# A change to a kernel

A Trainium2 kernel in raw Bass. Each change is traced through the code before it is run; then its result is given, and at the end why.

## The inputs

From the reference program:

~~~python
D_MODEL = 1024
BATCH = 1
SEQ = 512
DEPTH = 1
DEC_BATCH = 8
DEC_SEQ = 8
PAST_LEN = 4096
PAGE_SIZE = 128
RET_H = 4
RET_DK = 64
RET_DV = 128
DN_H = 4
DN_DK = 128
DN_DV = 128
CONV_W = 4
CHUNK = 64
ROPE_BASE = 10000.0
N_GROUPS = 4
EXPERTS_PER_GROUP = 4
N_EXPERTS = N_GROUPS * EXPERTS_PER_GROUP
TOP_K = 2
D_EXPERT = 256
PLE_DIM = 256
EPS = 1e-6
RET_QK = RET_H * RET_DK
RET_VW = RET_H * RET_DV
DN_QK = DN_H * DN_DK
DN_VW = DN_H * DN_DV
DN_CONV_CH = 2 * DN_QK + DN_VW
IN_WIDTHS = (RET_QK, RET_QK, RET_VW, RET_VW, DN_CONV_CH, DN_VW, DN_H, DN_H, D_MODEL, D_MODEL)
IN_COLS = sum(IN_WIDTHS)
kernel_name = "hybrid_retention_gdn_hmoe_step"
~~~

The reference program's inputs, by name, type and shape:

~~~text
x_prompt: float32 [1, 512, 1024]
x_sample: float32 [8, 8, 1024]
p_prompt: float32 [1, 1, 512, 256]
p_sample: float32 [1, 8, 8, 256]
state_ret: float32 [1, 8, 4, 64, 128]
state_dn: float32 [1, 8, 4, 128, 128]
state_conv: float32 [1, 8, 3, 1536]
norm_mix: float32 [1, 1024]
w_in: float32 [1, 1024, 5640]
conv_w: float32 [1, 4, 1536]
dn_a_log: float32 [1, 4]
dn_dt_bias: float32 [1, 4]
dn_norm: float32 [1, 128]
w_ret_up: float32 [1, 512, 1024]
w_dn_up: float32 [1, 512, 1024]
w_out: float32 [1, 1024, 1024]
norm_ffn: float32 [1, 1024]
w_router_group: float32 [1, 1024, 4]
b_router_group: float32 [1, 4]
w_router_expert: float32 [1, 1024, 16]
b_router_expert: float32 [1, 16]
w_gate_up: float32 [1, 16, 1024, 512]
w_down: float32 [1, 16, 256, 1024]
norm_ple: float32 [1, 1024]
w_ple_gate: float32 [1, 1024, 1024]
w_ple_proj: float32 [1, 256, 1024]
norm_final: float32 [1024]
~~~

## The kernel

This version passes the check below. Parts that the changes do not touch are left out, as marked.

~~~python
from contextlib import ExitStack
import numpy as np
import concourse.bass as bass
from concourse import mybir
F32 = mybir.dt.float32
U32 = mybir.dt.uint32
ALU = mybir.AluOpType
ACT = mybir.ActivationFunctionType
AX = mybir.AxisListType
P = 128
D = 1024
KD = D // P
# ... lines 13 to 19 left out
NCONV = 12
# ... lines 21 to 34 left out
PG_PRODUCTS = [(name, 0) for name in ("p1", "p2", "p5", "p6", "p3", "p7")] + [("p1", 1), ("p4", 0)] + \
              [(name, 1) for name in ("p2", "p5", "p6", "p3", "p7")] + [("tail", 0), ("tail", 1), ("p4", 1)]
MM_AT = {s: i + 1 for i, s in enumerate(PG_PRODUCTS)}
KEPT = {(name, q): 6 + 3 * q + i for q in range(2) for i, name in enumerate(["p1", "p5", "p6"])}
# ... lines 39 to 67 left out
def constant_tables():
# ... lines 69 to 81 left out
    c["low"] = (p[:, None] > p[None, :]).astype(f)
# ... lines 83 to 86 left out
        c[f"lev{s}"] = ((r // (2 * s) == l // (2 * s)) & ((r // s) % 2 == 0) & ((l // s) % 2 == 1)).astype(f)
    c["lev1t"] = np.tile(c["lev1"][:64].T, (2, 1))
    c["ident2"] = np.tile(np.eye(64, dtype=f), (2, 1))
    g = np.array(GAMMA, np.float64)
    i = p[None, None, :] - p[:, None, None]
    c["rdec"] = np.where(i >= 0, g[None, :, None] ** np.maximum(i, 0), 0.0).astype(f).reshape(P, -1)
    c["rdec_s"] = pad(np.where(same[:, None, :], c["rdec"].reshape(P, H, P)[:64, :, :64], 0.0).reshape(64, -1))
    g2 = g.reshape(2, 2).T.repeat(RDK, 0)
    c["rq"] = (0.125 * g2[:, :, None] ** (p[None, None, :] + 1)).astype(f).reshape(P, -1)
    c["rq_s"] = (0.125 * g2[:, :, None] ** (p[None, None, :64] % LS + 1)).astype(f).reshape(P, -1)
    c["rk"] = (g[None, :] ** (P - 1 - p[:, None])).astype(f)
    c["rk_s"] = pad(g[None, :] ** (LS - 1 - p[:64, None] % LS))
    c["rstep"] = (g2 ** P).astype(f)
    c["rstep_s"] = (g2 ** LS).astype(f)
    half = RDK // 2
    inv = (f(1.0) / (f(10000.0) ** (np.arange(half, dtype=f) / f(half)))).astype(f)
    pos = np.zeros((NT, P), f)
    for t in range(4):
        pos[t] = t * P + p
    pos[4, :64] = PAST + p[:64] % LS
    ang = (pos[:, :, None] * inv).astype(f).astype(np.float64)
    cos, sin = np.cos(ang), np.sin(ang)
    c["cos"] = cos.transpose(1, 0, 2).astype(f).reshape(P, -1)
    c["sin"] = np.stack([-sin, sin], 2).transpose(1, 0, 2, 3).astype(f).reshape(P, -1)
    c["row"] = pad((p[:64, None] // LS) % 4 == np.arange(4)[None, :])
    c["slot0"] = np.broadcast_to(CAP * np.arange(NEXP, dtype=f), (P, NEXP)).copy()
    earlier = np.arange(4)[None, :] < np.arange(4)[:, None]
    c["tie"] = np.broadcast_to(np.where(earlier, -np.finfo(f).tiny, 0.0).astype(f).reshape(1, 16), (P, 16)).copy()
    c["token"] = (p[:, None] + P * np.arange(NT)[None, :]).astype(f)
    return c
def const_layout():
    at, off = {}, 0
    for k, v in constant_tables().items():
        at[k] = (off, v.shape[1])
        off += v.shape[1]
    return at, off
def place(n):
    return 2 if n == len(CHUNKS) - 1 else n % 2
def landed(n):
    return 16 if place(n) == 2 else 16 * ((n + 1) // 2)
CHUNKS = ["qk", "v", "dq", "dk", "dv", "rg", "dz", "ga0", "ga1", "upr", "gb0", "gb1", "upd", "wo0", "wo1"]
def schedule():
    s = [("tk", k) for k in range(6)] + [("ss",), ("tk", 6), ("xr",)] + [("tmq", t) for t in range(4)]
    s += [("fS", 0, 0), ("fS", 0, 1), ("tmq", 4)]
    for t in range(NT):
        s += [("tmv", t)]
        if t >= 2: s += [("rO", t - 2), ("rU", t - 2)]
        if t < 4: s += [("rTq", t), ("rTk", t)]
        if t: s += [("rS", t - 1)]
# ... lines 136 to 159 stand in the diff
        on = [t for t in range(NT) if v in levels(t)]
        s += [("lA", v, t) for t in on if v < 64] + [("lY", v, t) for t in on]
        s += {2: [f(7, "p4"), ("rgs", 2), ("sw", 7, 1)], 4: [("rgs", 3)]}.get(v, [])
        for t in on:
            if v != levels(t)[-1]: s += [("lX", v, t)]
            if not by_blocks(v, t): s += [("lT", v, t)]
    s += sums(8) + [("gV", 0), ("gk", 0)]
    for t in range(NT):
        s += [("gV", t + 1), ("gk", t + 1)] if t + 1 < NT else []
        s += [("gW", t), ("gU", t), ("gq", t)]
    s += [("q2",)]
    dz = lambda g, name: [f(g, name)]
    s += [("sO", 0), ("sU", 0)] + dz(8, "p1") + dz(8, "p2") + [("sD", 1)] + dz(8, "p5") + [("sDs",)] + dz(8, "p6") + [("sO", 1), ("sU", 1)]
    s += dz(8, "p3") + [("sO4",)] + sums(9) + dz(8, "p7") + [("sD", 2), ("sw", 8, 0)] + dz(8, "p4") + [("sO", 2), ("sU", 2)] + dz(9, "p1") + dz(9, "p2")
    s += [("sw", 8, 1), ("sD", 3), ("sOt",)] + dz(9, "p5") + [("sUs", 0), ("sO", 3), ("sU", 3)] + dz(9, "p6") + [("sUs", 1)] + dz(9, "p3")
    s += [("wS", 0, 0), ("wS", 0, 1), ("sUs", 2)] + dz(9, "p7") + [("sw", 9, 0), ("sUs", 3)] + dz(9, "p4") + [("sw", 9, 1)]
    def fast_group(g):
        early = {3: [("nl", "oN")]}.get(g, [])
        late = [("oN",)] if g == 1 else []
        done = {2: [("nr", "oN")]}.get(g, [])
        sent = {2: [("ns", "oN")]}.get(g, [])
        nq = [[("nq", "oN", m)] if g == 1 else [] for m in range(H)]
        nxt = [[("wS", g + 1, i)] if g % 4 < 3 else [("wU", g // 4, 0, i)] for i in range(2)]
        rows = {1: [("uT", 0, 0), ("uT", 0, 1)], 2: [("uT", 0, 2), ("uT", 0, 3)], 6: [("uT", 1, i) for i in range(4)]}.get(g, [])
        return (early + [("wx", g, 0)] + done + nq[0] + [("wy", g, 1)] + nq[1] + [("wx", g, 2)] + nq[2] + [("wy", g, 3)] + nq[3] + sent
                + [("wy", g, 4)] + nxt[0]
                + [("wy", g, 5)] + late + rows + nxt[1] + [("wy", g, 6)])
    def fast_pair(r, q):
        nxt = [[("wU", r, 1, i)] if q == 0 else [("wS", 4, i)] if r == 0 else [] for i in range(2)]
        out = []
        for x in range(2):
            for j in range(7):
                out += [("ux" if j == 0 else "uy", r, q, x, j)]
                out += {4: nxt[x]}.get(j, [])
                if r == j == 0:
                    out += [("nf", "oN", 2 * q + x)]
        return out
    def wo_pair(p, early):
        out = []
        for j in range(7):
            out += early[j] + [("sx", p, j)]
            out += {1: [("sxp", p, 0), ("wo", 2 * p, 0)] + [("sxS", 1, i) for i in range(3) if p == 0], 3: [("sxu", p), ("sxp", p, 1)],
                    4: [("wo", 2 * p + 1, 1), ("sxp", p, 2)], 5: [("wo", 2 * p + 1, 0)], 6: [("wo", 2 * p, 1)]}.get(j, [])
        return out
    for r in range(2):
        for g in range(4 * r, 4 * r + 4):
            s += fast_group(g)
        s += fast_pair(r, 0) + fast_pair(r, 1)
    warm = lambda name, widths: [("warm", name + str(i), w) for i, w in enumerate(widths)]
# ... lines 209 to 226 left out
PAIR = {"ab", "tmv", "rS", "rO", "rN", "oN", "sUs", "wo"}
# ... lines 228 to 230 left out
GROUP = {"fa", "fd"}
NCG = NCONV // 2
# ... lines 233 to 235 left out
SINGLE = {"abT", "rt", "rtT", "cnt", "rTq", "rTk", "rO4", "rOt", "rU", "rUs", "gG", "gC", "gs", "gK", "gQ", "gA", "lY", "lX", "lT", "gV", "gk", "gW", "gU",
          "sD", "sDs", "sO", "sO4", "sOt", "sU", "x2a", "x2b", "x2c", "rank", "warm"}
CHUNK_OF = {"tmq": lambda s: 0, "tmv": lambda s: 1, "fa": lambda s: 2 + s[1] // 2, "fd": lambda s: 2 + s[1] // 2,
            "wx": lambda s: (7, 8, 10, 11)[s[1] // 2], "wy": lambda s: (7, 8, 10, 11)[s[1] // 2], "ux": lambda s: (9, 12)[s[1]], "uy": lambda s: (9, 12)[s[1]],
            "wo": lambda s: 13 + s[2]}
ACT_EVAC = {"ss", "tmq", "tmv", "rTk", "rO", "sO", "rO4", "rOt", "sO4", "sOt", "fa", "nS", "rN", "oN", "gs", "ab", "x2a", "x2b", "rt", "gA", "lY", "gW", "gU",
            "wx", "ux", "pp"}
DVE_EVAC = {"fd", "xr", "abT", "rTq", "rS", "rU", "rUs", "gC", "gG", "gK", "gQ", "lX", "lT", "gV", "gk", "sD", "sDs", "sU", "sUs", "wo", "wy", "uy",
# ... lines 244 to 250 left out
class Plan:
    def __init__(self):
        self.steps = schedule()
        self.evac, evacs = {}, {}
        self.order, self.mm, self.buf, self.before, self.chunk_last = {}, {}, {}, {}, {}
        count, nmm, nsingle, last, held = {}, 0, 1, {}, {}
        age = lambda b: self.mm.get(last.get(("half", b)), 0)
        for s in self.steps:
# ... lines 259 to 261 left out
            if k in PAIR or k in SINGLE or k in OWN or k in FAST or k in GROUP or k == "nS":
# ... lines 263 to 278 left out
            if k in GROUP:
                nmm += 1
                self.mm[s] = nmm
                if s[2] == "p1":
                    a = 0 if s[1] >= 8 or age(0) < age(3) else 3
                    held[s[1]] = {"p1": a, "p6": a, "p7": a, "p4": a, "p2": 1}
                    held[s[1]].update({name: 1 if s[1] >= 8 else 2 for name in ("p5", "p3")})
# ... lines 286 to 313 left out
def build(nc, a, o):
# ... lines 315 to 321 left out
    with ExitStack() as ctx:
# ... lines 323 to 325 left out
        def sem(name):
            if name not in sems:
                sems[name] = ctx.enter_context(nc.semaphore(name))
            return sems[name]
# ... lines 330 to 383 left out
        nrow = {"rN": [view(at, TOK) for at in (slot(24), slot(24) + TOK, slot(24) + 2 * TOK, slot(12))],
# ... lines 385 to 445 left out
        abT = rr[1]
# ... lines 447 to 550 left out
        def group_out(g, i):
            if g < NCG:
# ... lines 553 to 556 left out
        def second_half_of(g, i):
            out = group_out(g, i)
            if g >= NCG:
# ... lines 560 to 563 left out
        def kept(g, name):
            if name == "p1":
                return first_half(g, 0)
            i = 0 if name == "p6" else 1
            return rr[0][:, HALF * i:HALF * i + HALF] if g < NCG else group_out(g, i)[:, HALF:TOK]
# ... lines 569 to 593 left out
            return pair[plan.buf[s]][:, :, 0:HALF]
        def halves(s, n, w):
            return pair[plan.buf[s]][0:n, :, 0:2 * w].rearrange("p c (h w) -> p c h w", h=2)
        def by_half(ap):
            return ap.rearrange("p (h c) w -> p c h w", c=2)
        def heads(s, n, w):
            return single[plan.buf[s]][0:n, 0:H * w].rearrange("p (h w) -> p h w", h=H)
        def tri(t):
            return C("tri") if t < 4 else C("tri_s", 64)
        def bc(ap, n, a_, w):
            return ap.unsqueeze(2).broadcast_to([n, a_, w])
        def bh(ap, n, w):
            return ap.unsqueeze(1).broadcast_to([n, H, w])
        s_mm = sem("mm_done")
        def ev(kind):
            return sem(evac_sem(kind))
        def mm_wait(eng, s):
            eng.wait_ge(s_mm, plan.mm[s])
        def ev_wait(eng, s):
            eng.wait_ge(ev(s[0]), plan.evac[s])
        block = ctx.enter_context(nc.Block())
        @block.sync
        def _(sp):
            for i, (lo, hi) in enumerate(HEADK):
                sp.dma_start(uT[:, lo:hi, :], a["xT"][:, lo:hi, :]).then_inc(sem(f"ld_x{i}"), 16)
                sp.dma_start(ring[0][:, 512 * lo:512 * hi], a["w_qk"][:, 512 * lo:512 * hi]).then_inc(sem(f"ld_qk{i}"), 16)
                if i == 2:
                    sp.dma_start(const[:, 0:HEAD], a["const"][:, 0:HEAD]).then_inc(sem("ld_head"), 16)
            def store_decay():
                ev_wait(sp, ("gG",))
                sp.dma_start(g_rows[0, 0:H * LP].rearrange("(r c) -> r c", r=16), grow[0:16, :]).then_inc(sem("g_stored"), 16)
                sp.dma_start(g_rows[0, H * LP:].rearrange("(r c) -> r c", r=H), grow[32:36, 0:64]).then_inc(sem("g_stored"), 16)
            def load_decay():
                sp.wait_ge(sem("g_stored"), 32)
                sp.wait_ge(sem("ret_free"), 1)
                for at, lo, n in ((X_[0], 0, H * LP), (X_[4], H * LP, H * 64)):
                    sp.dma_start(view(at, n), g_rows[:, lo:lo + n].broadcast_to([P, n])).then_inc(sem("g_rows"), 16)
            def norm_rows():
                sp.wait_ge(sem("nrec"), 1)
                sp.dma_start(n_rows[0:P, :], sq[0]).then_inc(sem("n_stored"), 16)
                sp.wait_ge(sem("n_stored"), 16)
                mm_wait(sp, ("rUs", 1, 1))
                for m in range(H):
                    sp.dma_start(nrow["rN"][m], n_rows[32 * m:32 * m + 1, :].broadcast_to([P, TOK])).then_inc(sem("n_rows"), 16)
            for n, name in enumerate(CHUNKS):
                if n == 0:
                    continue
                if n == 2:
                    sp.dma_start(const[:, HEAD:], a["const"][:, HEAD:]).then_inc(sem("ld_const"), 16)
# ... lines 643 to 650 stand in the diff
                if n == 2:
                    mm_wait(sp, ("ss",))
                    sp.dma_start(sr, a["state_ret"]).then_inc(sem("ld_state"), 16)
            def load_gu(e):
                sp.dma_start(w_gu_flat[e % 4], a["w_gu"][e * P:(e + 1) * P, :]).then_inc(sem(f"wgu{e % 4}"), 16)
            def load_dn(e):
                sp.dma_start(w_dn_flat[e % 4], a["w_down"][e * P:(e + 1) * P, :]).then_inc(sem(f"wdn{e % 4}"), 16)
            free = {0: ("uy", 1, 1, 1, 6), 1: ("uy", 1, 1, 1, 6), 2: ("wo", ORDER[-1], 1), 3: ("wo", ORDER[-1], 1)}
            free.update({1: ("sx", 1, 5), 2: ("sx", 1, 6), 3: ("sx", 1, 6)})
            for e in range(4):
                mm_wait(sp, free[e])
                if e == 0:
                    sp.wait_ge(sem("mT"), 6)
                    sp.wait_ge(sem("mTv"), 2)
                    sp.wait_ge(sem("sd_stored"), 16)
                if e == 2:
                    load_dn(e)
                    sp.wait_ge(sem("xg0"), 16)
                if e == 3:
                    sp.wait_ge(sem("xg1"), 16)
                load_gu(e)
                if e != 2:
                    load_dn(e)
                if e == 0:
                    mm_wait(sp, ("sx", 1, 1))
                    sp.dma_start(w_proj.rearrange("p k c -> p (k c)"), a["w_proj"]).then_inc(sem("ld_p"), 16)
                    mm_wait(sp, ("sx", 1, 2))
                    sp.dma_start(pT, a["pT"]).then_inc(sem("ld_p"), 16)
            def store(p):
                sp.wait_ge(sem("y_ready"), 2 * p + 2)
                sp.dma_start(y_slots[p * P:p * P + P, :], yb[p % 2]).then_inc(sem(f"y_stored{p % 2}"), 16)
            def load_ov(e):
                sp.dma_start(w_gu_flat[0], a["w_gu"][bass.ds(e * P, P), :]).then_inc(sem("ov_w"), 16)
                sp.dma_start(w_dn_ov.rearrange("p k c -> p (k c)"), a["w_down"][bass.ds(e * P, P), :]).then_inc(sem("ov_w"), 16)
            for p in range(NPH - 2):
                if p == 4:
                    sp.wait_ge(sem("ov_ready"), 3)
                    n_ov = sp.value_load(ovi[0:1, NOV:NOV + 1], min_val=0, max_val=NOV)
                    e_ov = sp.value_load(ovi[0:1, 0:1], min_val=0, max_val=NEXP - 1)
                sp.wait_ge(sem("gu_mm"), p + 1)
                for e in range(NEXP - 4):
                    if last_phase(e) == p:
                        load_gu(e + 4)
                if p:
                    store(p - 1)
                for e in range(NEXP - 4):
                    if last_phase(e) == p - 1:
                        load_dn(e + 4)
            load_ov(e_ov)
# ... lines 700 to 722 left out
        def _(pe):
# ... lines 724 to 736 left out
            for s in STEPS:
# ... lines 738 to 741 left out
                if s == ("rS", 0):
# ... lines 743 to 779 left out
                elif k0 == "abT":
                    ev_wait(pe, ("ab",))
                    for t in range(NT):
                        last = nc.tensor.matmul(single[plan.buf[s]][0:ntok(t), 8 * t:8 * t + 8], abT[:, t * P:t * P + ntok(t)],
# ... lines 784 to 793 left out
                elif k0 in ("rTq", "rTk"):
                    t, n = s[1], ntok(s[1])
                    pe.wait_ge(sem("rot"), t + 1)
                    base = 0 if k0 == "rTq" else H * RDK
# ... lines 798 to 802 left out
                elif k0 == "rS":
                    t, n = s[1], ntok(s[1])
                    ev_wait(pe, ("rTq", t))
                    ev_wait(pe, ("rTk", t))
# ... lines 807 to 813 left out
                elif k0 == "rO":
                    t, n = s[1], ntok(s[1])
                    ev_wait(pe, ("rS", t))
                    ev_wait(pe, ("tmv", t))
                    if t:
                        ev_wait(pe, ("rU", t - 1))
# ... lines 820 to 831 left out
                elif k0 == "rO4":
                    ev_wait(pe, ("rS", 4))
                    ev_wait(pe, ("tmv", 4))
                    ev_wait(pe, ("rTq", 4))
# ... lines 836 to 857 left out
                elif k0 == "rU":
# ... lines 859 to 876 left out
                elif k0 in ("rN", "oN"):
                    pe.wait_ge(sem("nsq" if k0 == "rN" else "osq"), H)
                    pb = pair[plan.buf[s]]
                    for hf in range(2):
                        for m in range(H):
                            last = nc.tensor.matmul(pb[32 * m:32 * m + 32, hf, 0:HALF], C("ones")[:, 0:32],
                                                    (sqr if k0 == "rN" else sq)[m][:, hf * HALF:(hf + 1) * HALF], start=True, stop=True)
# ... lines 884 to 896 left out
                elif k0 in ("fa", "fd"):
# ... lines 898 to 900 left out
                    lhs = {"p1": w[0][0], "p2": w[0][1], "p5": wfast[0], "p6": wfast[1], "p3": wfast[2], "p7": w[1][0], "p4": w[1][1]}[name]
                    rhs = {"p1": fast_rows(0, 0), "p2": fast_rows(1, 0), "p5": usum[0], "p6": usum[1], "p3": fast_rows(1, 1),
                           "p7": fast_rows(0, 1), "p4": usum[2]}[name]
                    if name in ("p5", "p6", "p3", "p7"):
                        pe.wait_ge(sem("fsum"), 4 * g + {"p5": 1, "p6": 2, "p3": 3, "p7": 4}[name])
                    if g == 0 and name in ("p5", "p6", "p7"):
                        pe.wait_ge(sem("usum"), {"p5": 1, "p6": 2, "p7": 3}[name])
                    if g == 0 and name == "p4":
                        pe.wait_ge(sem("usum"), 4)
                    for k in range(4):
                        last = nc.tensor.matmul(group_bank(s), lhs[:, k, :], rhs[:, k, :], start=(k == 0 and name in ("p1", "p2", "p5")),
# ... lines 912 to 944 left out
                elif k0 == "gs":
# ... lines 946 to 1176 left out
                    nc.tensor.matmul(out, C("before")[0:n, 0:n], esum[0:n, i % 2, :], start=(i == 0), stop=True).then_inc(s_mm, 1)
# ... lines 1178 to 1341 left out
            for q in range(2):
# ... lines 1343 to 1357 left out
                pe.wait_ge(sem("pp"), KEPT["p1", q])
# ... lines 1359 to 1361 left out
                pe.wait_ge(sem("pp"), KEPT["p5", q])
                pe.wait_ge(sem("pg_sum"), SUM_AT["s4", q])
                part(bank_c, lambda c: pg_s4[q][:, c, :], lambda c: w_pg[1][:, c + 4, :], False)
                pe.wait_ge(sem("pp"), KEPT["p6", q])
# ... lines 1366 to 1379 left out
        def _(act):
# ... lines 1381 to 1390 left out
            for s in STEPS:
# ... lines 1392 to 1446 left out
                elif k0 == "tmv":
                    t, n = s[1], ntok(s[1])
                    mm_wait(act, s)
                    if t in (2, 3):
                        mm_wait(act, ("rU", t - 2))
# ... lines 1452 to 1454 left out
                elif k0 == "rTk":
# ... lines 1456 to 1458 left out
                elif k0 in ("rO", "sO"):
                    t, n = s[1], ntok(s[1])
                    mm_wait(act, s)
                    if k0 == "rO":
# ... lines 1463 to 1473 left out
                elif k0 == "fa":
                    _, g, name = s
                    mm_wait(act, s)
                    if g < NCG:
                        if g >= 2 and name in ("p1", "p4"):
                            act.wait_ge(sem("cacc"), 2 * g - 3 + (name == "p4"))
                        if g and name in ("p6", "p5"):
                            ev_wait(act, ("fd", g - 1, "p3" if name == "p6" else "p7"))
                    elif g == NCG:
                        if name == "p1":
                            ev_wait(act, ("fd", g - 1, "p7"))
                    elif g == 7:
                        act.wait_ge(sem("o_ret"), 2 if name in ("p5", "p4") else 1)
                    elif s == ("fa", 8, "p1"):
                        mm_wait(act, ("gk", 4))
                    copy(first_half(g, 1) if name == "p4" else kept(g, name), group_bank(s)).then_inc(ev(k0), 1)
                elif k0 == "sw":
                    _, g, i = s
                    if i == 0:
                        ev_wait(act, ("fd", g, "p3"))
                    else:
                        ev_wait(act, ("fd", g, "p7"))
                        ev_wait(act, ("fa", g, "p4"))
                    nc.scalar.activation(group_out(g, i), group_out(g, i), ACT.Silu).then_inc(sem("swish"), 1)
                elif k0 == "cvs":
# ... lines 1499 to 1501 left out
                elif k0 == "ct":
                    m = s[1]
                    if m % 2 == 0:
                        ev_wait(act, ("fd", m // 2, "p3"))
                    else:
                        ev_wait(act, ("fd", m // 2, "p7"))
                        ev_wait(act, ("fa", m // 2, "p4"))
# ... lines 1509 to 1512 left out
                    if m >= 2:
                        act.wait_ge(sem("cacc"), m - 1)
                    copy(acc[m % 2][:, 0:600], cbuf[m % 4][:, 0:600], conv_w[:, m, 0:1]).then_inc(sem("cnew"), 1)
                elif k0 == "nq" and s[1] == "rN":
                    m = s[2]
                    ev_wait(act, ("rOt",))
                    mm_wait(act, ("rUs", 1, 1))
                    nc.scalar.activation(sqr[m], o_ret[:, m, :], ACT.Square).then_inc(sem("nsq"), 1)
                elif k0 == "rN":
                    mm_wait(act, s)
                    copy(split(sq[0]), pair576(s)).then_inc(ev(k0), 1)
                elif k0 == "nS":
                    ev_wait(act, ("rN",))
                    nc.scalar.activation(sq[0], sq[0], ACT.Sqrt, bias=C("eps"), scale=1.0 / DV).then_inc(ev(k0), 1)
                elif k0 == "oN":
                    mm_wait(act, s)
                    nc.scalar.activation(split(sq[0]), pair576(s), ACT.Sqrt, bias=C("epsq2"),
                                         scale=1.0 / DV).then_inc(ev(k0), 1)
                elif k0 == "ns":
                    act.wait_ge(sem("nrec"), 2)
                    act.dma_start(n_rows[P:2 * P, :], sq[0]).then_inc(sem("n_stored"), 16)
                elif k0 == "nl":
                    act.wait_ge(sem("n_stored"), 32)
                    act.wait_ge(sem("sd_stored"), 16)
                    for m in range(H):
                        row = n_rows[P + 32 * m:P + 32 * m + 1, :]
                        act.dma_start(nrow["oN"][m], row.broadcast_to([P, TOK])).then_inc(sem("n_rows"), 16)
                elif k0 == "gs":
                    t, n = s[1], ntok(s[1])
                    mm_wait(act, s)
                    if t >= 3:
                        act.wait_ge(sem("ksum"), t - 2)
                    nc.scalar.activation(ksq[t % 3][0:n], single[plan.buf[s]][0:n, :].rearrange("p (h w) -> p h w", h=H), ACT.Square)\
                        .then_inc(ev(k0), 1)
                elif k0 == "gr" and s[1] == 0:
                    act.wait_ge(sem("kr2"), 1)
                    nc.scalar.activation(kr[:, 2], kr[:, 1], ACT.Sqrt).then_inc(sem("kr1"), 1)
                elif k0 == "gE":
                    t, n = s[1], ntok(s[1])
                    ev_wait(act, ("gC",))
                    act.wait_ge(sem("g_rows"), 32)
                    if t == 0:
                        nc.scalar.activation(gx[:, :, 0:4], gcum[:, :, 0:4], ACT.Exp)
                        nc.scalar.activation(gx[:, :, 4:8], sm[:, 2], ACT.Exp)
                    for h in range(H):
                        last = nc.scalar.activation(D2[t][:, h, :], Gr[t][0:n, h, :], ACT.Abs, bias=gcum[0:n, t, h:h + 1], scale=-1.0)
                    link(last)
                    nc.scalar.activation(D2[t], D2[t], ACT.Exp, scale=-1.0).then_inc(sem("gexp"), 1)
                    nc.scalar.activation(E[t], Gr[t], ACT.Exp).then_inc(sem("gexp"), 1)
# ... lines 1562 to 1568 stand in the diff
                    nc.scalar.activation(sm[:, 1, :, :], sm[:, 1, :, :], ACT.Ln, bias=C("ones")[:, 0:1])
                    nc.scalar.activation(beta[:, :, :], ab[:, :, 4:8], ACT.Sigmoid).then_inc(sem("ab_act"), 1)
                elif k0 == "gA":
                    t, n = s[1], ntok(s[1])
                    mm_wait(act, s)
                    src = heads(s, n, n)
                    for r in blocks(t):
                        last = copy(AD[t][r], src[r, :, r])
                    if t < 4:
                        last = copy(A21[t], src[0:64, :, 64:P])
                    last.then_inc(ev(k0), 1)
                elif k0 == "lY":
                    _, v, t = s
                    n = ntok(t)
                    mm_wait(act, s)
                    r = slice(0, n) if v < 64 else slice(64, P)
                    copy(Y[t][r], heads(s, n, 64)[r]).then_inc(ev(k0), 1)
                elif k0 == "lT" and s[1] == 32:
                    t = s[2]
                    ev_wait(act, s)
                    for r in blocks(t):
                        last = copy(XT[t][r, :, r], XD[t][r])
                    last.then_inc(sem("diag"), 1)
                elif k0 == "gW":
                    t, n = s[1], ntok(s[1])
                    mm_wait(act, s)
                    if t < 4:
                        copy(nwT[t], heads(s, P, n), -1.0).then_inc(ev(k0), 1)
                    else:
                        act.wait_ge(sem("zeroed"), 2)
                        src = single[plan.buf[s]][:, 0:256].rearrange("p (a b l) -> p a b l", a=8, b=4)
                        for b in range(4):
                            last = copy(nwz[:, :, 40 * b:40 * b + LS], src[:, :, b, :], -1.0)
                        last.then_inc(ev(k0), 1)
                elif k0 == "gU":
                    t, n = s[1], ntok(s[1])
                    mm_wait(act, s)
                    copy(U[t], single[plan.buf[s]][0:n, :].rearrange("p (h w) -> p h w", h=H)).then_inc(ev(k0), 1)
                    if t == 4:
                        mm_wait(act, ("gU", 4))
                        act.dma_start(sdn, a["state_dn"]).then_inc(sem("ld_state"), 16)
                elif k0 == "pq":
                    mm_wait(act, s)
                    copy(pp[0][:, 0:512], pair[0][:, 0, :])
                    copy(pp[0][:, 512:D], pair[1][:, 0, :]).then_inc(sem("pp"), 1)
                elif k0 == "wx":
                    _, g, j = s
                    mm_wait(act, s)
                    if j == 0:
# ... lines 1618 to 1707 left out
            def gate(k, j):
# ... lines 1709 to 1718 left out
                elif k % 2 and j:
                    act.wait_ge(sem("pg_mm"), MM_AT["p4", k // 2])
# ... lines 1721 to 1739 left out
            def keep(name, q):
                act.wait_ge(sem("pg_mm"), MM_AT[name, q])
                k, hf, j, bank = {"p1": (0, 0, 0, 0), "p6": (0, 1, 1, 0), "p5": (1, 1, 0, 2)}[name]
# ... lines 1743 to 1749 left out
            keep("p1", 0)
            table(ACT.Sigmoid)
            gate(0, 0)
            keep("p5", 0)
            half_square(0, 0)
            keep("p6", 0)
# ... lines 1756 to 1761 left out
            row_root(3)
            last_root(0)
            row_square(4)
            row_root(4)
            half_square(1, 0)
            keep("p1", 1)
            gate(1, 1)
            half_square(1, 1)
            gate(2, 0)
            keep("p5", 1)
            half_square(2, 0)
            last_root(1)
            keep("p6", 1)
            table(ACT.Sigmoid)
            gate(2, 1)
            table(ACT.Sqrt)
            half_square(2, 1)
            last_root(2)
            gate(3, 0)
            gate(4, 0)
            half_square(3, 0)
            half_square(4, 0)
            gate(4, 1)
            half_square(4, 1)
            gate(3, 1)
            table(ACT.Sqrt)
            last_root(4)
            half_square(3, 1)
            last_root(3)
            act.wait_ge(sem("r_last"), 2)
            copy(yout[1][:, 512:D], yout[1][:, 512:D], ms[:, 2, 3:4]).then_inc(sem("y_half"), 1)
            act.wait_ge(sem("y_half"), 1)
            act.dma_start(o["y"][3 * P:4 * P, 512:D], yout[1][:, 512:D]).then_inc(sem("out1"), 16)
        @block.vector
        def _(dve):
            V = nc.vector
            link_n = [0]
            def link(ins):
                link_n[0] += 1
                ins.then_inc(sem("dve_link"), 1)
                dve.wait_ge(sem("dve_link"), link_n[0])
            def key_sums(t):
                n = ntok(t)
                ev_wait(dve, ("gs", t))
                V.reduce_sum(kr[0:n, 0, t, :], ksq[t % 3][0:n], AX.X).then_inc(sem("ksum"), 1)
            def weight_sums(g, i):
                w = group_weights(g)
                if i == 0:
                    n = 2 + g // 2
                    dve.wait_ge(sem(f"ring{place(n)}"), landed(n))
                    mm_wait(dve, ("fa", g - 1, "p6"))
                    V.tensor_tensor(wfast[0], w[1][0], w[1][1], ALU.add).then_inc(sem("fsum"), 1)
                    dve.wait_ge(sem("fsum"), 4 * g + 1)
                    V.tensor_tensor(wfast[1], wfast[0], w[0][0], ALU.subtract).then_inc(sem("fsum"), 1)
                else:
                    mm_wait(dve, ("fd", g - 1, "p3"))
                    dve.wait_ge(sem("fsum"), 4 * g + 2)
                    V.tensor_tensor(wfast[2], w[0][1], wfast[1], ALU.subtract).then_inc(sem("fsum"), 1)
                    V.tensor_tensor(w[1][0], w[0][0], w[1][0], ALU.subtract).then_inc(sem("fsum"), 1)
            V.memset(rtmp, 1.0).then_inc(sem("rtmp_ones"), 1)
            for i in range(4):
                V.memset(cbuf[i][:, 0:3], 0.0)
            V.memset(ab[:, :, :], 0.0)
            V.memset(kr[:, 0], 1.0)
            V.memset(gx[:, :, :], 0.0)
            V.memset(lg[:, :, :], 0.0)
            V.memset(cum[:, :], 0.0)
            V.memset(top[:, :, :], 0.0)
            V.memset(rj[:, POS[4]], 0.0)
            V.memset(gmax[:, :], 0.0)
            link(V.memset(ms[:, :, :], 1.0))
            for s in STEPS:
                k0 = s[0]
                if k0 == "ss":
                    dve.wait_ge(sem("ld_vec"), 16)
                    def add(to, other, after):
                        if after:
                            dve.wait_ge(sem("xsum"), after)
                        V.tensor_tensor(xsq[:, to, :], xsq[:, to, :], xsq[:, other, :], ALU.add).then_inc(sem("xsum"), 1)
                    for k in range(KD):
                        dve.wait_ge(sem("xsq"), k + 1)
                        V.tensor_scalar(uT[:, k, :], uT[:, k, :], g_mix[:, k:k + 1], None, ALU.mult).then_inc(sem("xg"), 1)
                        if k % 2 and k > 1:
                            add(k - 3, k - 2, 0)
                    add(0, 2, 2)
                    add(6, 7, 0)
                    add(4, 6, 5)
                    add(0, 4, 6)
                elif k0 == "xr":
                    mm_wait(dve, s)
                    src = xr_bank
                    V.reciprocal(rcol[:, 0:4], src[:, 0:32].rearrange("p (t c) -> p t c", t=4)[:, :, 0])
                    V.reciprocal(rcol[0:64, 4:5], src[0:64, 32:33]).then_inc(ev(k0), 1)
                    link(V.reciprocal(rr[1], rr[0]))
                    V.memset(gcum[:, :, :], 0.0)
                    dve.wait_ge(sem("ld_const"), 16)
                    dve.wait_ge(sem("ld_small"), 16 * 3)
                    V.tensor_tensor(w_rt[:, :, :], w_rt[:, :, :], bc(g_ffn, P, KD, 32), ALU.mult)
                elif k0 == "tmv":
                    t, n = s[1], ntok(s[1])
                    mm_wait(dve, s)
                    V.tensor_tensor(uT[:, :, t * P:t * P + n], uT[:, :, t * P:t * P + n],
                                    rr[1][:, t * P:t * P + n].unsqueeze(1).broadcast_to([P, KD, n]), ALU.mult).then_inc(sem("uT"), 1)
                elif k0 == "abT":
# ... lines 1866 to 1873 left out
                elif k0 == "abF":
# ... lines 1875 to 1880 left out
                elif k0 == "rTq":
# ... lines 1882 to 1895 left out
                elif k0 == "rS":
# ... lines 1897 to 1900 left out
                elif k0 == "rU":
# ... lines 1902 to 1905 left out
                    else:
                        ev_wait(dve, ("rU", t - 1))
                        mm_wait(dve, ("rO", t))
# ... lines 1909 to 1918 left out
                elif k0 == "cvt":
# ... lines 1920 to 1931 left out
                elif k0 == "fd":
                    _, g, name = s
                    mm_wait(dve, s)
                    if name == "p2":
                        ev_wait(dve, ("fa", g, "p1"))
                        last = V.tensor_tensor(first_half(g, 0), first_half(g, 0), group_bank(s), ALU.add)
                    else:
                        keep = "p6" if name == "p3" else "p5"
                        ev_wait(dve, ("fa", g, keep))
                        for to, cols in second_half_of(g, 0 if name == "p3" else 1):
                            last = V.tensor_tensor(to, cols(kept(g, keep)), cols(group_bank(s)), ALU.add)
                    last.then_inc(ev(k0), 1)
                elif k0 == "fS" and s[1] not in POOL_SUMS:
# ... lines 1945 to 1962 left out
                elif k0 == "nr":
                    ev_wait(dve, ("nS",) if s[1] == "rN" else ("oN",))
                    V.reciprocal(sq[0], sq[0]).then_inc(sem("nrec"), 1)
                elif k0 == "nf":
                    _, kind, m = s
                    if kind == "rN":
# ... lines 1969 to 1977 left out
                elif k0 == "rgs":
# ... lines 1979 to 1994 left out
                elif k0 == "gX":
# ... lines 1996 to 2003 left out
                elif k0 == "gs" and s[1] >= 2:
                    key_sums(s[1] - 2)
                elif s == ("gr", 0):
# ... lines 2007 to 2011 left out
                elif k0 == "gr":
# ... lines 2013 to 2517 left out
            def out(name, q):
                after, k, hf, kept, bank = {"c11": ("p2", 0, 0, "p1", 1), "c12": ("p3", 0, 1, "p6", 2), "c22": ("p7", 1, 1, "p5", 0)}[name]
# ... lines 2520 to 2583 left out
        @block.gpsimd
        def _(pool):
            G = nc.gpsimd
            G.memset(qz, 0.0).then_inc(sem("zeroed"), 1)
            pool.wait_ge(sem("ld_const"), 16)
            for s in STEPS:
                k0 = s[0]
                if k0 == "tmq":
                    t, n = s[1], ntok(s[1])
                    ev_wait(pool, s)
                    if t >= 2:
                        mm_wait(pool, ("rTk", t - 2))
                        pool.wait_ge(sem("rkdec"), t - 1)
                    x4 = qk[t][0:n, :].rearrange("p (h a w) -> p h a w", h=2 * H, a=2)
                    r4 = rot[t % 2][0:n, :].rearrange("p (h a w) -> p h a w", h=2 * H, a=2)
                    m4 = rtmp[0:n, :].rearrange("p (h a w) -> p h a w", h=2 * H, a=2)
                    cos = C("cos", n).rearrange("p (t w) -> p t w", t=NT)[:, t, :]
                    sin = C("sin", n).rearrange("p (t a w) -> p t a w", t=NT, a=2)
                    cosb = cos.unsqueeze(1).broadcast_to([n, 2 * H, RDK // 2])
                    if t:
                        pool.wait_ge(sem("rot"), t)
                    for a_ in range(2):
                        G.tensor_tensor(r4[:, :, a_, :], x4[:, :, a_, :], cosb, ALU.mult).then_inc(sem("rot_part"), 1)
                        G.tensor_tensor(m4[:, :, a_, :], x4[:, :, 1 - a_, :],
                                        sin[:, t, a_, :].unsqueeze(1).broadcast_to([n, 2 * H, RDK // 2]), ALU.mult)\
                            .then_inc(sem("rot_part"), 1)
                    pool.wait_ge(sem("rot_part"), 4 * (t + 1))
                    G.tensor_tensor(rot[t % 2][0:n, :], rot[t % 2][0:n, :], rtmp[0:n, :], ALU.add).then_inc(sem("rot"), 1)
                    pool.wait_ge(sem("rot"), t + 1)
                    if t >= 2:
                        mm_wait(pool, ("rU", t - 2))
                    G.tensor_tensor(kdec_r[t % 2][0:n], rot[t % 2][0:n, H * RDK:].rearrange("p (h w) -> p h w", h=H),
                                    bc(C("rk", n) if t < 4 else C("rk_s", n), n, H, RDK), ALU.mult).then_inc(sem("rkdec"), 1)
                elif k0 == "nq" and s[1] == "oN":
                    m = s[2]
                    ev_wait(pool, ("sO", 3))
                    G.tensor_tensor(sq[m], o_dn[:, m, :], o_dn[:, m, :], ALU.mult).then_inc(sem("nsq"), 1)
                elif k0 == "rU" and s[1] == 3:
                    ev_wait(pool, s)
                    pool.dma_start(o["ret_prompt"], S_ret).then_inc(sem("state_stored"), 16)
                elif k0 == "vx":
                    h = s[1]
                    ev_wait(pool, ("tmv", 4))
                    for c in range(2):
                        hd = 2 * h + c
                        G.tensor_tensor(vexp[h][0:64, c], vt[4][0:64, hd * DV:(hd + 1) * DV].unsqueeze(1).broadcast_to([64, 4, DV]),
                                        bc(C("row", 64), 64, 4, DV), ALU.mult).then_inc(sem("vexp"), 1)
                elif s == ("rUs", 1, 1):
                    ev_wait(pool, s)
# ... lines 2633 to 2639 stand in the diff
                    pool.wait_ge(sem("cnew"), NCONV)
                    pool.dma_start(o["conv"], cnew).then_inc(sem("early_stored"), 16)
                elif k0 == "gE":
                    t, n = s[1], ntok(s[1])
                    pool.wait_ge(sem("gexp"), 2 * t + 1)
                    G.tensor_tensor(A[t], D2[t], bh(C("low") if t < 4 else C("low_s", 64), n, n), ALU.mult).then_inc(sem("gmask"), 1)
                    pool.wait_ge(sem("gmask"), 2 * t + 1)
                    G.tensor_tensor(D2[t], D2[t], bh(tri(t), n, n), ALU.mult).then_inc(sem("gmask"), 1)
                elif k0 == "fS" and s[1] in POOL_SUMS:
                    _, g, i = s
                    w = group_weights(g)
                    if i == 0:
                        n = 2 + g // 2
                        pool.wait_ge(sem(f"ring{place(n)}"), landed(n))
                        if g:
                            mm_wait(pool, ("fa", g - 1, "p6"))
                        G.tensor_tensor(wfast[0], w[1][0], w[1][1], ALU.add).then_inc(sem("fsum"), 1)
                        pool.wait_ge(sem("fsum"), 4 * g + 1)
                        G.tensor_tensor(wfast[1], wfast[0], w[0][0], ALU.subtract).then_inc(sem("fsum"), 1)
                    else:
                        if g:
                            mm_wait(pool, ("fd", g - 1, "p3"))
                        pool.wait_ge(sem("fsum"), 4 * g + 2)
                        G.tensor_tensor(wfast[2], w[0][1], wfast[1], ALU.subtract).then_inc(sem("fsum"), 1)
                        G.tensor_tensor(w[1][0], w[0][0], w[1][0], ALU.subtract).then_inc(sem("fsum"), 1)
                elif s == ("lY", 32, 0):
                    pool.wait_ge(sem("o_ret"), H)
                    G.memset(nwz, 0.0).then_inc(sem("zeroed"), 1)
                elif k0 == "l1":
                    t, n = s[1], ntok(s[1])
                    pool.wait_ge(sem("l1m"), t + 1)
                    G.tensor_tensor(X[t], bh(C("ident2", n), n, 64), X[t], ALU.subtract).then_inc(sem("l1X"), 1)
                elif k0 == "lA":
                    _, v, t = s
                    n = ntok(t)
                    q = plan.order[s]
                    if v == 2:
                        ev_wait(pool, ("gA", t))
                    if q > 4:
                        prev = [x for x in STEPS if x[0] == "lA"][q - 5]
                        mm_wait(pool, ("lY",) + prev[1:])
                    G.tensor_tensor(packed(masked[q % 4], t), AD[t], bh(C(f"lev{v}", n), n, 64), ALU.mult).then_inc(sem("lA"), 1)
                elif k0 == "gq":
                    t, n = s[1], ntok(s[1])
                    pool.wait_ge(sem("gx"), 1)
                    if t < 4:
                        G.tensor_tensor(E[t], E[t], cs[:, 0:H, t * P:t * P + n], ALU.mult).then_inc(sem("qe"), 1)
                    else:
                        mm_wait(pool, ("gU", 4))
# ... lines 2689 to 2792 left out
def kernel(x_prompt, x_sample, p_prompt, p_sample, state_ret, state_dn, state_conv, norm_mix, w_in, conv_w, dn_a_log,
# ... lines 2794 to 2802 left out
    a = {"const": np.concatenate(list(constant_tables().values()), 1)}
# ... lines 2804 to 2850 left out
~~~

## The check

Each version is built for the chip and then run in the instruction-level simulator with its race detector on. The run must end, and the outputs must be finite and agree with the reference within bounds. A version can fail by a data race, a semaphore race, a deadlock, NaN or inf, wrong values, a read of memory that it has not written, or a refusal by the build. The simulator fills memory that was never written with NaN and refuses most reads of bytes that still belong to an earlier tile.

## Change 1, to the kernel above

~~~diff
--- before.py
+++ after.py
@@ -136,24 +136,24 @@
     f = lambda g, name: (("fd" if name in ("p2", "p3", "p7") else "fa"), g, name)
     nq = [("nq", "rN", m) for m in range(H)]
     nf = [("nf", "rN", m) for m in NF_ORDER]
-    low = lambda g: [("cvt", 2 * g)] + sums(g + 1)
+    sums = lambda g: [("fS", g, 0), ("fS", g, 1)]
+    low = lambda g: [("ct", 2 * g), ("cvt", 2 * g)]
     high = lambda g: [("ct", 2 * g + 1), ("cvt", 2 * g + 1)]
-    sums = lambda g: [("fS", g, 0), ("fS", g, 1)]
     def middle(g, p2=(), p5=(), p6=(), p3=()):
-        return ([f(g, "p2")] + list(p2) + [f(g, "p5")] + list(p5) + [f(g, "p6")] + list(p6) + [f(g, "p3")]
-                + ([("ct", 2 * g)] if g < NCG else []) + list(p3) + [f(g, "p7")])
+        return ([f(g, "p2")] + list(p2) + [f(g, "p5")] + list(p5) + [f(g, "p6")] + [("fS", g + 1, 0)][:g < 7] + list(p6) + [f(g, "p3")]
+                + list(p3) + [f(g, "p7")] + [("fS", g + 1, 1)][:g < 7])
     gather = [[("gK", t), ("gQ", t)] for t in range(NT)]
     s += [("uS", 0), ("uS", 1), ("ab",), ("uS", 2), ("uS", 3), f(0, "p1"), ("abT",)]
-    s += middle(0, p6=[("abF",)]) + low(0) + [("rTq", 4), ("rTk", 4), ("rO", 3), f(0, "p4"), ("rU", 3), ("rS", 4), ("vx", 0), ("vx", 1)]
+    s += middle(0, p6=[("abA",)]) + [("rTq", 4), ("rTk", 4), ("rO", 3), f(0, "p4"), ("rU", 3), ("rS", 4), ("vx", 0), ("vx", 1), ("abF",)] + low(0)
     s += [f(1, "p1"), ("rO4",)] + high(0) + middle(1, p2=[("rUs", 0, 0), ("rUs", 0, 1)], p5=[("rUs", 1, 0), ("rUs", 1, 1)], p6=[("gC",), ("gG",)], p3=[("rOt",)] + nq)
     s += low(1) + [f(2, "p1"), f(1, "p4")] + high(1)
-    s += middle(2, p6=[("cvs", 0)]) + [("rN",), f(2, "p4"), ("gE", 0)] + low(2)
-    s += [f(3, "p1")] + high(2) + middle(3, p6=[("nS",), ("nr", "rN")], p3=[("gE", 1), ("gE", 2)]) + low(3)
-    s += [f(4, "p1"), f(3, "p4")] + high(3) + middle(4, p6=[("cvs", 1)], p3=[("gE", 3)] + nf[0:2]) + low(4)
+    s += middle(2, p6=[("gE", 0)]) + low(2) + [("rN",), f(2, "p4"), ("nS",), ("nr", "rN")]
+    s += [f(3, "p1")] + high(2) + middle(3, p6=[("gE", 1), ("gE", 2)]) + low(3)
+    s += [f(4, "p1"), f(3, "p4")] + high(3) + middle(4, p6=[("cvs", 1), ("cvs", 0)]) + low(4) + nf[0:2]
     s += [f(5, "p1"), ("gs", 0), f(4, "p4"), ("gs", 1)] + high(4)
-    s += middle(5, p2=[("gs", 2)], p5=[("gs", 3)], p6=[("gs", 4), ("gE", 4)]) + [("gr", 0), ("cvt", 10), ("gX",), ("gr", 1)] + sums(6)
+    s += middle(5, p2=[("gs", 2)], p5=[("gs", 3)], p6=[("gs", 4), ("gE", 3), ("gE", 4)]) + [("gr", 0)] + low(5) + [("gX",), ("gr", 1)]
     s += [f(6, "p1"), f(5, "p4")] + high(5)
-    s += middle(6, p5=sum(gather, []), p6=[("cvs", 2)], p3=[("sw", 6, 0)]) + sums(7) + [("rgs", 0), f(7, "p1"), f(6, "p4"), ("sw", 6, 1)] + nf[2:4] + [("rgs", 1)]
+    s += middle(6, p5=[("cvs", 2)] + sum(gather, []), p3=[("sw", 6, 0)]) + [("rgs", 0), f(7, "p1"), f(6, "p4"), ("sw", 6, 1)] + nf[2:4] + [("rgs", 1)]
     s += [("gA", t) for t in range(NT)] + [("l1", t) for t in range(NT)]
     s += middle(7, p3=[("sw", 7, 0)])
     for v in LEVELS:
@@ -643,8 +643,8 @@
                 if n >= 2:
                     if n == 4:
                         store_decay()
+                        load_decay()
                     if n == 5:
-                        load_decay()
                         norm_rows()
                     mm_wait(sp, ("wy", NFAST - 1, 6) if place(n) == 2 else plan.chunk_last[n - 2])
                 sp.dma_start(ring[place(n)], a["w_" + name]).then_inc(sem(f"ring{place(n)}"), 16)
@@ -1562,7 +1562,7 @@
                 elif k0 == "ab":
                     mm_wait(act, s)
                     copy(split(abT), pair576(s)).then_inc(ev(k0), 1)
-                elif k0 == "abT":
+                elif k0 == "abA":
                     act.wait_ge(sem("ab_abs"), 1)
                     nc.scalar.activation(sm[:, 1, :, :], sm[:, 1, :, :], ACT.Exp, scale=-1.0)
                     link(nc.scalar.activation(glast[:, 0, :], a_log, ACT.Exp))
@@ -2633,7 +2633,7 @@
                     pool.dma_start(o["ret_sample"], sr).then_inc(sem("state_stored"), 16)
                     pool.wait_ge(sem("state_stored"), 32)
                     G.memset(idx1[:, :], 0).then_inc(sem("ret_free"), 1)
-                elif s == ("fd", 2, "p7"):
+                elif s == ("fd", 5, "p7"):
                     for i in range(NOV * BS // P):
                         pool.dma_start(y_slots[NEXP * CAP + i * P:NEXP * CAP + i * P + P, :], a["zeros"]).then_inc(sem("early_stored"), 16)
                 elif s == ("cvt", NCONV - 1):
~~~

### Trace

1. The hunks, in order.
   - `low(g)` now emits `("ct", 2g), ("cvt", 2g)` and drops `sums(g + 1)`. `middle(g)` loses its `ct` and gains `("fS", g+1, 0)` after p6 and `("fS", g+1, 1)` after p7, for g < 7. This touches `wfast[0..2]`, `w[1][0]` and `fsum`.
   - A step `abA` is inserted in `middle(0)`, and `abF` moves behind `vx`. This touches `sm`, `beta`, `glast` and `ab_act`.
   - `gE` 0, 1 and 2 come earlier and `gE` 3 later. `cvs 0` goes behind `cvs 1`, and `cvs 2` moves to p5. `nS`/`nr` come earlier, and `nf[0:2]` later.
   - SP: `load_decay()` moves from n == 5 to n == 4. It writes views of `X_[0]` and `X_[4]` and increments `g_rows`.
   - ACT: the branch `abT` is renamed `abA`.
   - Pool: the zero stores move from `("fd", 2, "p7")` to `("fd", 5, "p7")`, with `early_stored` increments.

2. Python level. `[("fS", g + 1, 0)][:g < 7]` slices with a bool: one element for g = 0..6 and none for g = 7. Groups 1..7 are therefore emitted once each, group 0 stays in the head, and groups 8 and 9 come from the explicit `sums(8)` and `sums(9)`. `ct` and `cvt` 0..11 also appear once each: `low(5)` gives ct 10 and cvt 10, and `high(5)` gives 11. `cnew` still reaches `NCONV`.

3. Are `wfast` overwrites safe when fS(g+1,0) moves ahead of p3? It waits `mm_wait(dve, ("fa", g - 1, "p6"))` for its own g. Matmuls complete in order on TensorE, so p5 (reading `wfast[0]`) and p6 (reading `wfast[1]`) of the earlier group are done. p3 reads `wfast[2]`, rewritten only in part 1 behind `mm_wait(dve, ("fd", g - 1, "p3"))`. p7 and p4 of the earlier group read that group's own `w[1]`. Closed for TensorE readers.

4. Does part 0 of one group overtake part 1 of the group before? fS(g,1) reads `wfast[1]` and takes `fsum` to 4g+4; p6 of g proves only `fsum >= 4g+2`. Where one engine does both groups, its queue issues them in order. VectorE is a strict FIFO, so its own increments of `fsum` come in order. For an engine change the order used to come from fd(g, p7), which needs `fsum` 4g+4 and preceded the sums on VectorE. That edge is gone.

5. The change of engine depends on `POOL_SUMS`, whose line is left out. Take {0, 1} first: fS(2,0) on VectorE follows the rUs(1,1) evacuation. Pool issues vx after fS(1,1), and `vexp` would tie rUs to vx, though the rUs matmul's wait is in left-out lines. For {0} alone, fS(1,0) follows p6 of group 0, which also waits `usum` 2; the engine of `uS` is left out. If `uS` ran on Pool it would follow fS(0,1); otherwise `wfast[1]` would be exposed. Open, as a possible fault only.

6. Can the earlier part 0 deadlock? VectorE now waits for p6 of g before evacuating p3. p6 needs its bank emptied of p1 by ACT, and `fsum` 4g+2, produced in the previous middle. ACT's fa(g, p6) waits fd(g-1, p3), which is earlier. The ring: fS(2,0) needs chunk 3, fS(4,0) in middle(3) needs chunk 4, and fS(6,0) in middle(5) needs chunk 5. Chunk 4 waits for group 1's last matmul, p4, issued before middle(2). Chunk 5 waits for group 3's p4, issued before middle(4). Both are earlier, so there is no cycle.

7. SP at n == 4: `store_decay` waits gG, then `load_decay` waits `g_stored` 32 and `ret_free` 1, before chunk 4's load. gG is in middle(1). `ret_free` comes from Pool at rUs(1,1), also in middle(1), after `state_stored` 32. Neither needs chunk 4. gE 0 in middle(2) waits `g_rows` 32, for which all producers lie in middle(1). No cycle.

8. Is the earlier write to `X_[0]` and `X_[4]` still ordered behind old readers? Formerly the n == 4 wait for `plan.chunk_last[2]` came first as well. Now only gG and `ret_free` stand before it. `ret_free` follows the evacuated rUs(1,1) and both completed state stores, DMA semaphores in full. rOt lies after gG in TensorE order and is no longer covered. The memory map behind `X_` is left out, so an overlap with rOt's inputs cannot be shown. `ret_free` is the explicit guard for this area. Open, without evidence of overlap.

9. `abA`: ACT waits `ab_abs` 1, produced by VectorE in the earlier abT step by its place in the chain. It then writes `sm`, `glast` and `beta` and increments `ab_act`. VectorE's `abF` now sits behind rS 4 and before low(0). gC and gG, which follow from the decay values, are in middle(1). The step matches no printed branch on another engine, like other single-engine steps. Closed.

10. Convolution buffers. ACT `ct(m)` for m = 2 waits `cacc` 1, from cvt 0 in low(0). For m = 4 in low(2) it waits `cacc` 3, from cvt 2 in low(1), reached long before. For m = 10 it waits 9, from cvt 8 in low(4). Each even ct waits `ev_wait(act, ("fd", m // 2, "p3"))`, already earlier. fa(2, p1) waits `cacc` 1 and fa(5, p1) waits 7; seven convolutions 0..6 precede the latter. Closed.

11. gr 0 now precedes ct 10 on ACT. ACT's gr 0 waits `kr2` from VectorE's gr 0, which precedes VectorE's cvt 10. VectorE's cvt 10 then needs ct 10, behind ACT's gr 0. One direction only; closed.

12. `cvs` 1 before 0: any wait for part 1 in the old order had to count two, and both are still complete before gs 0 in list order. The lines of cvs are left out. A wait for part 0 alone would have to count one, and its printed consumer gq comes far later, after `gx` and the gs steps. No failure follows from printed lines. `cvs 2` in middle(6) p5 follows high(5), so cvt 11 precedes it.

13. Norm rows: nS waits rN's evacuation, nr waits nS, and nf is later than before. SP `norm_rows` waits `nrec` 1 and rUs(1,1), still after the chunk 4 iteration's wait. It can run about a group earlier, and the printed guard on `nrow["rN"]`, the rUs matmul, is intact.

14. gE: ACT issues t = 0, 1, 2, 3, 4 in that order, so `gexp` 2t+1 on Pool keeps its meaning, and `gmask` likewise. gE 3 and 4 in middle(5) precede gK and gA in middle(6). Pool reaches fS or the stores afterwards without anything it needs being behind it. The zero stores remain ahead of cvt 11, so `early_stored` is raised in the same order.

15. Weighing: no certain fault on the printed lines. The riskiest new access is the write of `wfast[1]` in fS(g+1,0), closed for TensorE by `mm_wait(dve, ("fa", g - 1, "p6"))` and for sums on one engine by that engine's own wait on `fsum` before the write. What is left is a possible race at a change of engine, data first and `fsum` with it, and a smaller one at `X_`. The forecast is a pass, with real doubt.

Verdict before the run: it passes the check (chance of passing: 60 in 100).

### Result

The version failed with a semaphore race.

~~~text
SemaphoreRace: DVE (I-5381) increments semaphore 159:fsum from 4 to 5 and is not ordered after PE (I-601)'s wait for it >= 3, which can be met by Pool (I-7140) (incremented it to 3) and also by this update: on hardware the wait may pass after either.
~~~

## Trying a fix

Step 4 found the lost edge and step 5 its place. Pool's `fS(0,1)` raises `fsum` to 3, p3 of group 0 waits for 3, and VectorE's `fS(1,0)` makes 4 into 5 behind p6 only. Part 0 must wait for `4 * g`, in the Pool branch too.

~~~diff
--- before.py
+++ after.py
@@ -1811,4 +1811,5 @@
                     dve.wait_ge(sem(f"ring{place(n)}"), landed(n))
                     mm_wait(dve, ("fa", g - 1, "p6"))
+                    dve.wait_ge(sem("fsum"), 4 * g)
                     V.tensor_tensor(wfast[0], w[1][0], w[1][1], ALU.add).then_inc(sem("fsum"), 1)
                     dve.wait_ge(sem("fsum"), 4 * g + 1)
@@ -2654,4 +2655,5 @@
                         if g:
                             mm_wait(pool, ("fa", g - 1, "p6"))
+                            pool.wait_ge(sem("fsum"), 4 * g)
                         G.tensor_tensor(wfast[0], w[1][0], w[1][1], ALU.add).then_inc(sem("fsum"), 1)
                         pool.wait_ge(sem("fsum"), 4 * g + 1)
~~~

Waiting for `fsum` 4 puts VectorE's increment to 5 after the increments that p3 and p7 count, and its write of `wfast[1]` after Pool's read. `fS(0,1)` needs nothing from group 0's matmuls, so no cycle arises; later groups wait only for earlier sums. The early load into `X_`, the moved `cvs` steps, whose lines are left out, and the moved `gE` steps could still show a fault that this one hid. Chance of passing: 66 in 100.

The patched version passed the check.

The pass confirms that `fsum` was the fault, and no second one showed; no chip ran it. VectorE's hunk cures it, giving up the overlap of `fS(1,0)` with Pool's `fS(0,1)`. The forecast credits it with ordering the write of `wfast[1]`, but the existing `dve.wait_ge(sem("fsum"), 4 * g + 1)` did that. Pool's hunk, under `if g:`, is unproven: "must" there rests on the left-out `POOL_SUMS`.

## Why change 1 failed

The race detector's rule is that a wait must not be satisfiable by an increment ordered neither after it nor after those it counted. Before the change, `sums(1)` followed `fd(0, "p7")`, whose matmul proved that p3's wait for 3 and p7's wait for 4 had passed. On a chip p3 could be let through early to an unfinished `wfast[2]`: the Trainium skill's architecture page says engines synchronise only through semaphores. That outcome is not run.

The trace in hindsight. Step 4 found the lost edge, "p6 of g proves only `fsum >= 4g+2`". Step 5 then left it "Open, as a possible fault only", and step 15 forecast a pass over it. The omitted `POOL_SUMS` line was not needed to see that the engine changes: Pool's branch guards its matmul waits with `if g:`, while `weight_sums` reads `("fa", g - 1, "p6")` unguarded, so group 0 belongs on Pool and VectorE's first group follows a Pool group. Step 5's escape through `usum` rested on the engine of `uS`, which is not printed, and no printed line of the failing version orders VectorE's first sum after `fS(0, 1)`.

Step 5's "otherwise `wfast[1]` would be exposed" is false, and with it step 15's race with "data first". A count of 5 takes all four Pool increments and VectorE's own, so VectorE's wait for 4g+1 protects that write. Only the first increment of `fsum` was unordered.

Step 3 checked buffers read by TensorE, and no step asked whose increment could meet p3's wait.

Step 14 places gA in middle(6); it is emitted after middle(6) and before middle(7), so the order that the step claims still holds. The patched version keeps step 8's move of `load_decay`, so that suspicion was no failure under the check.

To carry over. When a change moves a step earlier and two engines increment one counting semaphore, check each wait on it at the handover: an increment that the wait does not count but that could also meet it must come after that wait has passed, or after all the increments that the wait counts.
